# A change to a kernel

A Trainium2 kernel in raw Bass. Each change is traced through the code before it is run; then its result is given, and at the end why.

## The inputs

From the reference program:

~~~python
D_MODEL = 1024
BATCH = 1
SEQ = 2048
DEPTH = 1
DEC_BATCH = 8
DEC_SEQ = 4
PAST_LEN = 16384
PAGE_SIZE = 128
D_MIX = D_MODEL
GROUP_W = D_MIX // 4
N_HEADS = 4
HEAD_K = GROUP_W // N_HEADS
HEAD_V = GROUP_W // N_HEADS
GLA_RANK = 16
GATE_NORM = 16.0
CONV_W = 3
POOL_WINDOWS = (2, 4, 8, 16)
POOL_GROUP = GROUP_W // len(POOL_WINDOWS)
POOL_BUF = max(POOL_WINDOWS) - 1
N_META = 16
CHUNK = 16
EPS = 1e-6
COLS = (('a_q', GROUP_W), ('a_k', GROUP_W), ('a_v', GROUP_W), ('a_lr', GLA_RANK), ('a_z', GROUP_W),
        ('b_b', GROUP_W), ('b_c', GROUP_W), ('b_v', GROUP_W), ('b_z', GROUP_W),
        ('c_q', GROUP_W), ('c_f', GROUP_W), ('c_i', GROUP_W), ('c_z', GROUP_W),
        ('d_v', GROUP_W), ('d_z', GROUP_W))
D_IN = sum(w for _, w in COLS)
kernel_name = 'hymba_gla_conv_hgrn2_pool_step'
F32 = jnp.float32
_drawn_inputs = setup_inputs
def setup_inputs(seed: int = 0) -> dict:
    key = jax.random.key(seed)
    ks = jax.random.split(key, 19)
    def nrm(k, shape, scale):
        return jax.random.normal(k, shape, jnp.float32) * scale
    return {
        'x_prompt': nrm(ks[0], (BATCH, SEQ, D_MODEL), 1.0),
        'x_sample': nrm(ks[1], (DEC_BATCH, DEC_SEQ, D_MODEL), 1.0),
        'state_gla': nrm(ks[2], (DEPTH, DEC_BATCH, N_HEADS, HEAD_K, HEAD_V), 0.5),
        'state_conv': nrm(ks[3], (DEPTH, DEC_BATCH, CONV_W - 1, GROUP_W), 1.0),
        'state_hgrn': nrm(ks[4], (DEPTH, DEC_BATCH, N_HEADS, HEAD_K, HEAD_V), 0.5),
        'state_pool': nrm(ks[5], (DEPTH, DEC_BATCH, POOL_BUF, GROUP_W), 1.0),
        'meta_tokens': nrm(ks[6], (N_META, D_MODEL), 1.0),
        'norm_pre': 1.0 + nrm(ks[7], (DEPTH, D_MODEL), 0.1),
        'norm_post': 1.0 + nrm(ks[8], (DEPTH, D_MODEL), 0.1),
        'w_in': nrm(ks[9], (DEPTH, D_MODEL, D_IN), D_MODEL ** -0.5),
        'gla_w_a2': nrm(ks[10], (DEPTH, GLA_RANK, GROUP_W), GLA_RANK ** -0.5),
        'gla_b_a': nrm(ks[11], (DEPTH, GROUP_W), 0.1),
        'gla_norm': 1.0 + nrm(ks[12], (DEPTH, GROUP_W), 0.1),
        'conv_w': nrm(ks[13], (DEPTH, CONV_W, GROUP_W), CONV_W ** -0.5),
        'hgrn_gamma': nrm(ks[14], (DEPTH, GROUP_W), 1.0),
        'hgrn_norm': 1.0 + nrm(ks[15], (DEPTH, GROUP_W), 0.1),
        'pool_w': nrm(ks[16], (DEPTH, len(POOL_WINDOWS), POOL_GROUP, POOL_GROUP), POOL_GROUP ** -0.5),
        'pool_scale': 1.0 + nrm(ks[17], (DEPTH, GROUP_W), 0.1),
        'w_out': nrm(ks[18], (DEPTH, D_MIX, D_MODEL), D_MIX ** -0.5),
    }
def setup_inputs(seed=0):
    import zlib
    import numpy as np
    out = dict(_drawn_inputs(seed))
    spreads = {}
    factors = {}
    for name, (base, spread) in spreads.items():
        noise = np.random.default_rng([zlib.crc32(name.encode()), seed]).standard_normal(out[name].shape)
        drawn = base * np.exp(spread * noise) if base else spread * noise
        out[name] = __import__('jax').numpy.asarray(drawn.astype(out[name].dtype))
    for name, factor in factors.items():
        out[name] = (out[name] * factor).astype(out[name].dtype)
    return out
~~~

## The kernel

This version passes the check below. Parts that the changes do not touch are left out, as marked.

~~~python
from contextlib import ExitStack
import concourse.bass as bass
from concourse import mybir
F32 = mybir.dt.float32
F16 = mybir.dt.float16
BF16 = mybir.dt.bfloat16
U8 = mybir.dt.uint8
ACT = mybir.ActivationFunctionType
ALU = mybir.AluOpType
D = 1024
KD = D // 128
GW = 256
HK = 64
RANK = 16
SEQ = 2048
# ... lines 16 to 18 left out
TT = 256
CH = 128
NT = SEQ // TT
POOLB = 15
EPS = 1e-6
SH = 16.0
SW = 256.0
CS = 1.0 / (SH * SW)
OS = 1.0 / SW
# ... lines 28 to 30 left out
COL = dict(a_q=0, a_k=256, a_v=512, a_lr=768, a_z=784, b_b=1040, b_c=1296, b_v=1552, b_z=1808,
           c_q=2064, c_f=2320, c_i=2576, c_z=2832, d_v=3088, d_z=3344)
ORDER = ("c_q", "c_f", "a_q", "a_k", "a_z", "a_v", "c_i", "c_z", "d_v", "d_z", "b_b", "b_c", "b_v", "b_z")
# ... lines 34 to 55 left out
SIGNALS = dict(
# ... lines 57 to 67 left out
    yp=4, ss=2, yln=2, yr=2, yg=2, yo=2,
# ... lines 69 to 72 left out
def nth(name, i, k):
    if name in ("tcp", "tlc"):
        return 1 if i == 0 else 2
    if i == 0:
        return k
    return FIRST.get(name, SIGNALS[name]) + (i - 1) * SIGNALS[name] + k
# ... lines 79 to 88 left out
def program(nc, a, outs):
    ctx = ExitStack()
    with ctx:
        def sb(name, shape, dt=F32):
            return ctx.enter_context(nc.sbuf_tensor(name, shape, dt))
        def ps(name, cols=512):
# ... lines 95 to 98 left out
        wo_hi = sb("wo_hi", [128, KD, D], F16)
        wo_lo = sb("wo_lo", [128, KD, D], F16)
        H_hi = [sb(f"h_hi{n}", [128, KD * TT], F16) for n in range(2)]
        H_lo = [sb(f"h_lo{n}", [128, KD * TT], F16) for n in range(2)]
        m_hi = sb("m_hi", [128, KD * TT], F16)
        m_lo = sb("m_lo", [128, KD * TT], F16)
        XIN = sb("xin", [128, D])
        XRES = sb("xres", [128, D])
        gpost = sb("gpost", [128, D])
        G = [sb(f"G{n}", [128, 2, TT]) for n in range(3)]
        A = [sb(f"A{n}", [128, 4, CH]) for n in range(2)]
        VI = sb("VI", [128, 2, 2 * GW])
        S = [[sb(f"S{br}{n}", [128, 2, HK]) for n in range(2)] for br in range(2)]
        Q = [sb(f"Q{br}", [128, 2, TT]) for br in range(2)]
        K = [sb(f"K{br}", [128, 2, TT]) for br in range(2)]
        B = [sb(f"B{br}", [128, 2, TT]) for br in range(2)]
        X1, X3, X4 = (sb(f"X{n}", [128, 2, TT + 16]) for n in (1, 3, 4))
        X2 = sb("X2", [128, 2, TT])
# ... lines 117 to 119 left out
        eye = sb("eye", [128, CH], U8)
        masks0 = sb("masks0", [T0, 4 * 24 + T0], U8)
        keep = sb("keep", [128, TT], U8)
        keep0 = sb("keep0", [128, T0], U8)
        rcnt = sb("rcnt", [128, 2, META + 1])
        pw = sb("pw", [128, 2, 128])
        a2 = sb("a2", [2 * RANK + 1, GW])
        lrb = sb("lrb", [2 * RANK + 1, TT])
        seqm = sb("seqm", [T0, DB + 1])
        vec = sb("vec", [128, 6, 2])
# ... lines 130 to 136 stand in the diff
        V_G, V_PS, V_CW = 0, 2, 3
        pj = [ps("pj0"), ps("pj1")]
        SC = [ps("sc0"), ps("sc1")]
        M0, M1 = ps("m0"), ps("m1")
        op = ps("op", D)
        stage = [t[:, 2 * n:2 * n + 2, :].rearrange("p k n -> p (k n)").bitcast(F32)
                 .rearrange("p (k n) -> p k n", k=2) for t in (wo_hi, wo_lo) for n in range(4)]
        lr_stage = X1[:, 0, 0:KD * RANK].rearrange("p (k n) -> p k n", k=KD)
        tin = X4[:, :, :].rearrange("p j t -> p (j t)")
        TD = K[0][:, :, 64:64 + DB * POOLB].rearrange("p j (b w) -> p j b w", b=DB)
        TB = K[0][:, :, 192:192 + DB * 2].rearrange("p j (b w) -> p j b w", b=DB)
        tl = K[1][:, :, 64:112]
        SS = [t[:, :].bitcast(F32).rearrange("p (b j v) -> p b j v", b=DB, j=2) for t in (m_hi, m_lo)]
        KTS = [H_hi[0][:, 512 * (br + 1):512 * (br + 2)].bitcast(F32).rearrange("p (j n) -> p j n", j=2)
               for br in range(2)]
        h_first = [t[:, 0:KD * T0].rearrange("p (k t) -> p k t", k=KD) for t in (H_hi[0], H_lo[0])]
        m_first = (H_hi[0][:, 1536:1536 + KD * T0].rearrange("p (k t) -> p k t", k=KD),
                   H_lo[0][:, 512:512 + KD * T0].rearrange("p (k t) -> p k t", k=KD))
# ... lines 155 to 160 stand in the diff
            return [t[:, :].rearrange("p (k t) -> p k t", k=KD) for t in (H_hi[i % 2], H_lo[i % 2])]
        def m_of(i):
            if i == 0:
                return m_first
            return [t[:, :].rearrange("p (k t) -> p k t", k=KD) for t in (m_hi, m_lo)]
        def scaled(br, lv):
            return G[(7 * br + lv) % 3]
        eq_of = (X3, G[2])
        ke_of = (X4, G[0])
        def keys_of(i, br, rows):
            if i == 0:
                return KTS[br][0:rows, :, :]
            t = (X2, G[1])[br]
            return t[0:rows, :, :].rearrange("p c (j n) -> p (c j) n", j=2)
        s = {n: ctx.enter_context(nc.semaphore("s_" + n)) for n in SIGNALS}
# ... lines 176 to 182 stand in the diff
        for n in range(2):
            once["wold%d" % n] = ctx.enter_context(nc.semaphore("o_wold%d" % n))
        given, last = {}, {}
        def at(name, i, k):
            return s[name], nth(name, i, k)
        def give(eng, name, i, k):
            n = nth(name, i, k) - given.get(name, 0)
            assert n > 0, (name, i, k)
            given[name] = nth(name, i, k)
            last[eng.engine] = (s[name], given[name])
            return s[name], n
        def give1(eng, name):
            given["o_" + name] = given.get("o_" + name, 0) + 1
            last[eng.engine] = (once[name], given["o_" + name])
            return once[name], 1
        def own(eng):
            return last[eng.engine]
        def filled(i, name):
            return s["pj"], FILL[i, name] + 1
        def bank(i, name):
            return pj[FILL[i, name] % 2]
# ... lines 204 to 207 left out
        def seqs(t, at_, n, w, lo, hi):
            return t[:, :, at_:at_ + n * w].rearrange("p j (b w) -> p j b w", w=w)[:, :, :, lo:hi]
# ... lines 210 to 218 left out
        def _(sp):
            def load_x(i, c):
                if i == 0:
                    sp.dma_start(XIN[0:META, :], a["meta_tokens"]).then_inc(s["xin"], 16)
                    sp.dma_start(XIN[META:T0, :], a["x_sample"].rearrange("b t d -> (b t) d")).then_inc(s["xin"], 16)
                    return
                if c == 0:
                    sp.wait_ge(*at("xt", i - 1, 2 if i == 1 else 4))
                else:
                    sp.wait_ge(*at("xt", i, 2))
                sp.dma_start(XIN[:, :], a["x_prompt"][(i - 1) * TT + c * CH:(i - 1) * TT + c * CH + CH, :]
                             ).then_inc(s["xin"], 16)
            def load_res(i, c):
                if i == 0:
                    sp.wait_ge(once["wolo"], 2 * KD)
                    sp.dma_start(XRES[0:META, :], a["meta_tokens"]).then_inc(s["xre"], 16)
                    sp.dma_start(XRES[META:T0, :], a["x_sample"].rearrange("b t d -> (b t) d")).then_inc(s["xre"], 16)
                    return
                sp.wait_ge(*at("yst", i, 16 * c))
                sp.dma_start(XRES[:, :], a["x_prompt"][(i - 1) * TT + c * CH:(i - 1) * TT + c * CH + CH, :]
                             ).then_inc(s["xre"], 16)
            def store_y(i, c):
                sp.wait_ge(*at("yo", i, c + 1))
                if i == 0:
                    sp.dma_start(outs["y_sample"].rearrange("b t d -> (b t) d"), XRES[META:T0, :]).then_inc(s["yst"], 16)
                    return
                sp.dma_start(outs["y_prompt"][(i - 1) * TT + c * CH:(i - 1) * TT + c * CH + CH, :], XRES[:, :]
                             ).then_inc(s["yst"], 16)
            w_src = a["w_in"].rearrange("(k p) n -> p k n", p=128)
            def unit(u):
                g, k = u // 4, 2 * (u % 4)
                if u >= NSTAGE:
                    sp.wait_ge(once["whi"], 2 * (u - NSTAGE + 1))
                    sp.wait_ge(once["wlo"], 2 * (u - NSTAGE + 1))
                lo, hi = COL[ORDER[2 * g]], COL[ORDER[2 * g + 1]]
                if hi == lo + GW:
                    sp.dma_start(stage[u % NSTAGE], w_src[:, k:k + 2, lo:lo + 2 * GW]).then_inc(once["wld%d" % (u % NSTAGE)], 32)
# ... lines 256 to 266 left out
            sp.dma_start(tin[0:DB * POOLB, 0:GW], a["state_pool"].rearrange("b t c -> (b t) c")).then_inc(once["tin"], 16)
            sp.dma_start(tin[0:DB * 2, GW:2 * GW], a["state_conv"].rearrange("b t c -> (b t) c")).then_inc(once["tin"], 16)
# ... lines 269 to 292 left out
            sp.dma_start(gpost[:, :], a["norm_post"].unsqueeze(0).broadcast_to([128, D])).then_inc(once["gp"], 16)
            sp.dma_start(outs["pool_sample"][:, 0:POOLB - DS, :], a["state_pool"][:, DS:POOLB, :]).then_inc(once["sout"], 16)
            sp.wait_ge(s["tlc"], nth("tlc", 0, 1))
            sp.dma_start(outs["conv_sample"].rearrange("b t c -> (b t) c"), XIN[0:DB * 2, 0:GW]).then_inc(once["sout"], 16)
            sp.dma_start(outs["pool_sample"][:, POOLB - DS:POOLB, :], XIN[0:DB * DS, GW:2 * GW]).then_inc(once["sout"], 16)
            sp.wait_ge(once["sv"], 4)
            for br, name in enumerate(("gla_sample", "hgrn_sample")):
                for hh in range(2):
                    for j in range(2):
                        sp.dma_start(outs[name][:, 2 * j + hh, :, :].rearrange("b k v -> k b v"), half(SS[br], hh)[:, :, j, :]
                                     ).then_inc(once["svout"], 16)
            sp.wait_ge(once["su"], 4)
            for u in range(2 * KD):
                n, k, col = u % 2, u // 2, 512 * (u % 2)
                if u >= 2:
                    sp.wait_ge(once["wohi"], u - 1)
                    sp.wait_ge(once["wolo"], u - 1)
                sp.dma_start(wo_stage[n], a["w_out"][128 * k:128 * k + 128, col:col + 512]).then_inc(once["wold%d" % n], 16)
            load_res(0, 0)
            sp.wait_ge(once["sout"], 16 * 3)
            load_x(2, 0)
            store_y(0, 0)
            load_x(2, 1)
            for i in range(2, NT + 1):
                load_res(i - 1, 0)
                if i < NT:
                    load_x(i + 1, 0)
                store_y(i - 1, 0)
                load_res(i - 1, 1)
                store_y(i - 1, 1)
# ... lines 323 to 340 stand in the diff
        def level_parts(i, br, lv):
            h = LEVELS[lv]
            pre = (slice(None),) * (3 if i == 0 else 2)
            L, R = pre + (slice(0, h),), pre + (slice(h, 2 * h),)
            Gv, Bv, Qv, Kv = (split(x, i, lv)[0] for x in (scaled(br, lv), B[br], Q[br], K[br]))
            return Gv, Bv, Qv, Kv, L, R, pre + (slice(h - 1, h),)
        def exponents(i, br, lv):
            Gv, Bv, Qv, Kv, L, R, M = level_parts(i, br, lv)
# ... lines 349 to 352 left out
            if br == 0 and lv == 1:
                pool.wait_ge(*at("up", i, 0))
            if br == 0 and lv == 2 and i > 0:
                pool.wait_ge(*at("qt", i, 0))
# ... lines 357 to 360 left out
            pool.tensor_tensor(Gv[R], Bv[R], mid, ALU.subtract).then_inc(*give(pool, "gs", i, 2 * n + 1))
            pool.tensor_tensor(Gv[L], mid, Bv[L], ALU.subtract).then_inc(*give(pool, "gs", i, 2 * n + 2))
        def factors(i, br, lv):
            Gv, Bv, Qv, Kv, L, R, M = level_parts(i, br, lv)
            n = at_level(i, br, lv)
            if lv == levels(i)[0]:
                pool.wait_ge(*at("qc" if br else "q", i, 1))
                pool.wait_ge(*at("kc" if br else "k", i, 1))
            pool.wait_ge(*at("ge", i, n + 1))
            pool.tensor_tensor(Gv[R], Gv[R], Qv[R], ALU.mult).then_inc(*give(pool, "gm", i, 2 * n + 1))
            pool.tensor_tensor(Gv[L], Gv[L], Kv[L], ALU.mult).then_inc(*give(pool, "gm", i, 2 * n + 2))
        def key_exponents(i, br):
            g, b = ke_of[br], B[br]
            if br == 0:
                if i > 0:
                    pool.wait_ge(*at("mlo", i - 1, 3))
# ... lines 377 to 381 left out
            if i == 0:
                pool.tensor_tensor(g[:, :, 0:META], b[:, :, META - 1:META].broadcast_to([128, 2, META]),
                                   b[:, :, 0:META], ALU.subtract).then_inc(*give1(pool, "pool"))
# ... lines 385 to 393 left out
        def key_product(i, br):
# ... lines 395 to 398 left out
            pool.tensor_tensor(K[br][:, :, 0:T], K[br][:, :, 0:T], ke_of[br][:, :, 0:T],
                               ALU.mult).then_inc(*give(pool, "kh", i, br + 1))
        def sample_values(n):
            br, j = n // 2, n % 2
            if n:
                pool.wait_ge(once["su"], n)
# ... lines 405 to 409 left out
            m.then_inc(*give1(pool, "vx"))
        @block.gpsimd
        def _(_pool):
            for t in (A[0], A[1], pw):
                pool.memset(t[:], 0.0).then_inc(*give1(pool, "zero"))
            pool.wait_ge(*own(pool))
            pool.memset(lrb[2 * RANK:2 * RANK + 1, :], 1.0).then_inc(*give1(pool, "zero"))
# ... lines 417 to 445 left out
        def proj(i, name, js=(0, 1)):
# ... lines 447 to 450 left out
            if i == 0:
                pe.wait_ge(once["whi"], 8 * (col // (2 * GW) + 1))
                pe.wait_ge(once["wlo"], 8 * (col // (2 * GW) + 1))
# ... lines 454 to 499 left out
        def transpose_x(i, c):
# ... lines 501 to 508 left out
            for n in range(2):
# ... lines 510 to 512 left out
                m.then_inc(s["xt"], 1)
        def scores(i, br, lv):
            T, NC, C = dims(i)
            n = at_score(i, br, lv)
            if n or i:
                pe.wait_ge(*at("am", i, 2 * n))
            if lv < DIAG:
                pe.wait_ge(*at("gm", i, 2 * at_level(i, br, lv) + 2))
            for c in range(NC):
                for j in range(2):
                    for hh in range(2):
                        if lv < DIAG:
                            h, g = LEVELS[lv], scaled(br, lv)
                            w = split(g, i, lv)[1] if i == 0 else CH
                            L = half(g, hh)[:, j, c * CH:c * CH + w]
                            R = L.rearrange("p (b w) -> p b w", w=2 * h)[:, :, h:2 * h]
# ... lines 529 to 547 left out
        def updates(i, br):
# ... lines 549 to 559 left out
            m.then_inc(s["up"], 1)
        def attend(i, br):
            T, NC, C = dims(i)
            pe.wait_ge(*at("am", i, 2 * at_score(i, br, DIAG) + 2))
# ... lines 564 to 573 left out
        def recall(i, br):
            T, NC, C = dims(i)
            pe.wait_ge(*at("qt", i, br + 1))
# ... lines 577 to 587 left out
            for c in range(NC):
                pe.wait_ge(*at("st", i, 2 * br + c))
                for j in range(2):
                    for hh in range(2):
                        m = pe.matmul(half(M0, hh)[:, j * TT + c * CH:j * TT + c * CH + C], half(S[br][c], hh)[:, j, :],
                                      half(Q[br], hh)[:, j, c * CH:c * CH + C], start=False, stop=True, skip_group_check=True)
                m.then_inc(s["o"], 1)
        def pool_product(i):
            T, NC, C = dims(i)
            b = bank(i, "po")
# ... lines 598 to 601 left out
            for j in range(2):
                if i == 0:
                    pe.matmul(b[:, j * T:j * T + META], pw[:, j, :], X3[:, j, POOLB:POOLB + META], start=True, stop=True)
                    m = pe.matmul(b[:, j * T + META:j * T + T0].rearrange("p (b w) -> p b w", w=DS), pw[:, j, :],
                                  seqs(X3, 32, DB, POOLB + DS, POOLB, POOLB + DS)[:, j], start=True, stop=True)
                else:
                    m = pe.matmul(b[:, j * T:j * T + T], pw[:, j, :], X3[:, j, POOLB:POOLB + T], start=True, stop=True)
            m.then_inc(s["pj"], 1)
        def head_sums(i, br):
# ... lines 611 to 613 left out
            for j in range(2):
                m = pe.matmul(M1[:, j * TT:j * TT + T], bones[:, :], X3[:, j, 0:T], start=True, stop=True)
            m.then_inc(s["ns"], 1)
        def out_product(i, c, n):
            T, NC, C = dims(i)
            hi, lo = m_of(i)
            if n == 0:
                pe.wait_ge(*at("mlo", i, 4))
                if i == 0:
                    pe.wait_ge(once["wohi"], 2 * KD)
                    pe.wait_ge(once["wolo"], 2 * KD)
# ... lines 625 to 639 stand in the diff
            for j in range(2):
                pe.transpose(b[:, 128 * j:128 * j + DB * POOLB], tin[0:DB * POOLB, 128 * j:128 * j + 128],
                             ident[0:DB * POOLB, 0:DB * POOLB])
                m = pe.transpose(b[:, GW + 128 * j:GW + 128 * j + DB * 2], tin[0:DB * 2, GW + 128 * j:GW + 128 * j + 128],
                                 ident[0:DB * 2, 0:DB * 2])
            m.then_inc(s["pj"], 1)
        def tails_out(i):
            b = bank(i, "tails")
            fill_wait(i, "tails")
            if i == 0:
                pe.wait_ge(once["tl"], 2)
                todo = ((tl, 0, DB * 2, 0), (tl, DB * 2, DB * DS, GW))
            else:
                pe.wait_ge(*at("hz", i, 4))
                todo = ((tailB, 0, 2, 0), (tailD, 0, POOLB, GW))
            for t, lo, cols, col in todo:
                for j in range(2):
                    m = pe.transpose(b[0:cols, col + 128 * j:col + 128 * j + 128], t[:, j, lo:lo + cols], ident[:, :])
            m.then_inc(s["pj"], 1)
        def sample_updates(n):
            br, j = n // 2, n % 2
            pe.wait_ge(once["vx"], n + 1)
# ... lines 662 to 665 left out
            if n >= 2:
                pe.wait_ge(once["sv"], n - 1)
# ... lines 668 to 670 left out
            m.then_inc(once["su"], 1)
        @block.tensor
        def _(_pe):
# ... lines 674 to 715 left out
            for i in range(1, NT + 1):
# ... lines 717 to 745 left out
                out_product(i - 1, dims(i - 1)[1] - 1, 1)
# ... lines 747 to 767 left out
                    transpose_x(i + 1, 1)
                proj(i, "b_b")
                recall(i, 1)
                if i < NT:
                    low_rank(i + 1)
                else:
                    tails_out(i)
# ... lines 775 to 786 stand in the diff
            act.activation(out[:, :, 0:T], pair(bank(i, name), T), ACT.Copy, scale=scale).then_inc(*give(act, sem, i, k))
        def upper(u):
            g, k = u // 4, 2 * (u % 4)
            act.wait_ge(once["wld%d" % (u % NSTAGE)], 32 * (u // NSTAGE + 1))
            for n in range(2):
                act.activation(w_hi[:, k + n, 2 * GW * g:2 * GW * (g + 1)], stage[u % NSTAGE][:, n, :], ACT.Copy,
                               scale=gs[:, k + n:k + n + 1]).then_inc(*give1(act, "whi"))
        def w_out_upper(u):
            n, k, col = u % 2, u // 2, 512 * (u % 2)
            act.wait_ge(once["wold%d" % n], 16 * (u // 2 + 1))
            act.activation(wo_hi[:, k, col:col + 512], wo_stage[n], ACT.Copy, scale=SW).then_inc(*give1(act, "wohi"))
        def x_norm(i, c):
            T, NC, C = dims(i)
            act.wait_ge(*at("xin", i, 16 * (c + 1) if i else 32))
            if i == 1:
                act.wait_ge(*at("qc", 0, 1))
            elif i and c == 0:
                act.wait_ge(*at("up", i - 1, 1))
            elif i:
                act.wait_ge(*at("gz", i - 1, 2))
            act.wait_ge(*own(act))
            act.activation(junk[0:C, :], XIN[0:C, :], ACT.Square, accum_out=sx[0:C, c:c + 1]).then_inc(*give(act, "ssx", i, c + 1))
            act.wait_ge(*own(act))
            act.activation(sx[0:C, c:c + 1], sx[0:C, c:c + 1], ACT.Ln, scale=1.0 / D,
                           bias=cst[0:C, 0:1]).then_inc(*give(act, "rln", i, c + 1))
            act.wait_ge(*own(act))
            act.activation(sx[0:C, c:c + 1], sx[0:C, c:c + 1], ACT.Exp, scale=-0.5).then_inc(*give(act, "rs", i, c + 1))
        def x_hi(i, c):
            T, NC, C = dims(i)
            if i >= 2 and c == 0:
                act.wait_ge(*filled(i - 2, "c_z"))
                if i == 2:
                    act.wait_ge(*at("yp", 0, 2))
                    act.wait_ge(once["su"], 4)
            for n in range(2):
                act.wait_ge(*at("xt", i, 2 * c + n + 1))
                act.activation(h_of(i)[0][:, 4 * n:4 * n + 4, c * CH:c * CH + C],
                               op[:, 512 * n:512 * n + 512].rearrange("p (k t) -> p k t", k=4)[:, :, 0:C],
                               ACT.Copy).then_inc(*give(act, "hhi", i, 2 * c + n + 1))
        def low_rank_out(i):
# ... lines 827 to 830 left out
            act.activation(lrb[0:2 * RANK, 0:T], bank(i, "lr")[0:2 * RANK, 0:T], ACT.Copy, scale=CS).then_inc(*give(act, "lr", i, 1))
        def alpha_log(i):
# ... lines 833 to 839 left out
            act.activation(E, pair(bank(i, "la"), T), ACT.Abs).then_inc(*give(act, "lab", i, 1))
            act.wait_ge(*own(act))
            act.activation(E, E, ACT.Exp, scale=-1.0).then_inc(*give(act, "lex", i, 1))
            act.wait_ge(*own(act))
            act.activation(E, E, ACT.Ln, bias=1.0).then_inc(*give(act, "llg", i, 1))
        def forget_log(i):
# ... lines 846 to 848 left out
            act.activation(E, E, ACT.Exp, scale=-1.0).then_inc(*give(act, "fex", i, 1))
            act.wait_ge(*own(act))
            act.activation(E, E, ACT.Ln, bias=1.0).then_inc(*give(act, "flg", i, 1))
        def forget_key(i):
            T, NC, C = dims(i)
            act.wait_ge(*at("kcs", i, 1))
            act.activation(K[1][:, :, 0:T], K[1][:, :, 0:T], ACT.Exp).then_inc(*give(act, "kc", i, 1))
        def query_log(i):
# ... lines 857 to 859 left out
            act.activation(E, E, ACT.Exp, scale=-1.0).then_inc(*give(act, "qex", i, 1))
            act.wait_ge(*own(act))
            act.activation(E, E, ACT.Ln, bias=1.0).then_inc(*give(act, "qlg", i, 1))
        def query_sigmoid(i):
# ... lines 864 to 866 left out
            act.activation(E, E, ACT.Exp).then_inc(*give(act, "qsg", i, 1))
# ... lines 868 to 874 left out
        def values_out(i, c):
            T, NC, C = dims(i)
            act.wait_ge(*filled(i, "vi%d" % c))
            if i == 1:
                act.wait_ge(once["vx"], 4)
            if i and c == 0:
                act.wait_ge(*at("o", i, 0))
            act.activation(VI[0:C, c, :], bank(i, "vi%d" % c)[0:C, :], ACT.Copy, scale=CS).then_inc(*give(act, "vi", i, c + 1))
        def level_exp(i, br, lv):
# ... lines 884 to 887 left out
            act.activation(g, g, ACT.Exp, scale=SCALE[br]).then_inc(*give(act, "ge", i, n + 1))
        def decays(i, br):
            T, NC, C = dims(i)
            act.wait_ge(*at("bsc", i, br + 1))
            if br == 0:
                if i:
                    act.wait_ge(*at("mlo", i - 1, 4))
            else:
                act.wait_ge(*at("sc", i, 2 * at_score(i, 1, 4) + 2))
            act.activation(eq_of[br][:, :, 0:T], B[br][:, :, 0:T], ACT.Exp, scale=SCALE[br]).then_inc(*give(act, "eq", i, br + 1))
            ends = B[br][:, :, META - 1:T0:DS] if i == 0 else B[br][:, :, CH - 1:TT:CH]
            if i == 1:
                act.wait_ge(once["sdec"], 4 * (br + 1))
            if i:
                act.wait_ge(*at("st", i - 1, dims(i - 1)[1] * (br + 1)))
            act.activation(dec[br][:, :, 0:9 if i == 0 else 2], ends, ACT.Exp, scale=SCALE[br]).then_inc(*give(act, "dc", i, br + 1))
        def key_decays(i, br):
# ... lines 905 to 907 left out
            act.activation(g, g, ACT.Exp, scale=SCALE[br]).then_inc(*give(act, "ke", i, br + 1))
        def keys_out(i, br):
            T, NC, C = dims(i)
            act.wait_ge(*at("kt", i, br + 1))
            if br == 0:
                act.wait_ge(*at("qc", i, 1))
            act.wait_ge(*own(act))
            act.activation(keys_of(i, br, C), M1[0:C, 0:256 * NC].rearrange("p (n k) -> p n k", k=128),
                           ACT.Copy).then_inc(*give(act, "kte", i, br + 1))
        def pooling_values(i):
# ... lines 918 to 920 left out
            if i:
                act.wait_ge(*at("mg", i - 1, 4))
                act.activation(X1[:, :, POOLB:POOLB + T], P, ACT.Copy, scale=CS).then_inc(*give(act, "ud", i, 1))
                return
            act.wait_ge(once["wlr"], 2)
            act.activation(X1[:, :, POOLB:POOLB + META], P[:, :, 0:META], ACT.Copy, scale=CS).then_inc(*give1(act, "act"))
# ... lines 927 to 930 left out
        def square(i, br):
# ... lines 932 to 935 left out
            else:
                act.wait_ge(*at("mlo", i, 2))
            act.activation(X3[:, :, 0:T], M0[:, :].rearrange("p (j t) -> p j t", j=2)[:, :, 0:T],
                           ACT.Square).then_inc(*give(act, "sq", i, br + 1))
        def inv_rms(i, br):
            T, NC, C = dims(i)
            act.wait_ge(*at("ns", i, br + 1))
            act.activation(X3[:, :, 0:T], M1[:, :].rearrange("p (j t) -> p j t", j=2)[:, :, 0:T], ACT.Ln,
                           scale=1.0 / HK, bias=cst[:, 0:1]).then_inc(*give(act, "nl", i, br + 1))
            act.wait_ge(*own(act))
            act.activation(X3[:, :, 0:T], X3[:, :, 0:T], ACT.Exp, scale=-0.5).then_inc(*give(act, "nr", i, br + 1))
        def gate_in(i, n):
# ... lines 948 to 950 left out
            elif n == 2:
                act.wait_ge(*at("cv", i, 6))
                act.wait_ge(*at("hz", i, 4))
                if i == 0:
                    act.wait_ge(once["tl"], 2)
# ... lines 956 to 958 left out
        def gate_log(i, n):
# ... lines 960 to 962 left out
            act.activation(E, E, ACT.Exp, scale=-1.0).then_inc(*give(act, "zex", i, n + 1))
            act.wait_ge(*own(act))
            act.activation(E, E, ACT.Ln, bias=1.0).then_inc(*give(act, "zlg", i, n + 1))
        def gate_sigmoid(i, n):
# ... lines 967 to 969 left out
            act.activation(E, E, ACT.Exp).then_inc(*give(act, "zsg", i, n + 1))
        def mix_hi(i, n):
# ... lines 972 to 974 left out
            if n == 0 and i == 1:
                act.wait_ge(once["svout"], 16 * 8)
            elif n == 0 and i:
                act.wait_ge(*at("yp", i - 1, 4))
            act.activation(m_of(i)[0][:, k:k + 2, :], X[:, :, 0:T], ACT.Copy).then_inc(*give(act, "mhi", i, n + 1))
        def conv_gate(i):
            act.wait_ge(*at("mlo", i, 1))
            evac(i, "b_c", X4, "bc", 1)
# ... lines 983 to 995 stand in the diff
            act.wait_ge(*own(act))
            act.activation(sy[0:C, c:c + 1], sy[0:C, c:c + 1], ACT.Ln, scale=1.0 / D,
# ... lines 998 to 1009 stand in the diff
            act.preload_act_table_set("natural_log_exp_and_others")
            act.wait_ge(once["cst"], 1)
            act.wait_ge(once["wlr"], 1)
            act.activation(w_lr[:, :, 0:RANK], lr_stage, ACT.Copy).then_inc(*give1(act, "wlrh"))
            x_norm(0, 0)
            x_hi(0, 0)
# ... lines 1016 to 1018 left out
            b = bank(0, "tin")
            for j in range(2):
                act.activation(TD[:, j, :, :], b[:, 128 * j:128 * j + DB * POOLB].rearrange("p (b w) -> p b w", b=DB), ACT.Copy)
                m = act.activation(TB[:, j, :, :], b[:, GW + 128 * j:GW + 128 * j + DB * 2].rearrange("p (b w) -> p b w", b=DB),
                                   ACT.Copy)
# ... lines 1024 to 1161 left out
                gate_log(i, 2)
                if i < NT:
                    alpha_log(i + 1)
                inv_rms(i, 1)
                gate_sigmoid(i, 2)
                mix_hi(i, 2)
            gate_in(NT, 3)
# ... lines 1169 to 1176 stand in the diff
            for n in range(2):
                col = slice(2 * GW * g, 2 * GW * (g + 1))
                dve.scalar_tensor_tensor(w_lo[:, k + n, col], stage[u % NSTAGE][:, n, :], gs[:, k + n:k + n + 1],
                                         w_hi[:, k + n, col], ALU.mult, ALU.subtract).then_inc(*give1(dve, "wlo"))
        def w_out_lower(u):
            n, k, col = u % 2, u // 2, 512 * (u % 2)
            dve.wait_ge(once["wohi"], u + 1)
            dve.scalar_tensor_tensor(wo_lo[:, k, col:col + 512], wo_stage[n], SW, wo_hi[:, k, col:col + 512], ALU.mult,
                                     ALU.subtract).then_inc(*give1(dve, "wolo"))
        def x_scale(i, c):
            T, NC, C = dims(i)
            dve.wait_ge(*at("rs", i, c + 1))
            dve.tensor_scalar(XIN[0:C, :], XIN[0:C, :], sx[0:C, c:c + 1], SH, ALU.mult, ALU.mult).then_inc(*give(dve, "xn", i, c + 1))
        def x_lo(i, c):
            T, NC, C = dims(i)
            hi, lo = h_of(i)
            for n in range(2):
                dve.wait_ge(*at("hhi", i, 2 * c + n + 1))
                dve.tensor_tensor(lo[:, 4 * n:4 * n + 4, c * CH:c * CH + C],
                                  op[:, 512 * n:512 * n + 512].rearrange("p (k t) -> p k t", k=4)[:, :, 0:C],
                                  hi[:, 4 * n:4 * n + 4, c * CH:c * CH + C], ALU.subtract).then_inc(*give(dve, "hlo", i, 2 * c + n + 1))
        def alpha_sum(i):
# ... lines 1199 to 1201 left out
            dve.scalar_tensor_tensor(E, pair(bank(i, "la"), T), 0.0, E, ALU.min, ALU.subtract).then_inc(*give(dve, "lls", i, 1))
# ... lines 1203 to 1215 left out
        def forget_in(i):
# ... lines 1217 to 1221 left out
            if i == 1:
                dve.wait_ge(*filled(0, "tails"))
            dve.tensor_scalar(z, pair(bank(i, "c_f"), T), CS, None, ALU.mult).then_inc(*give(dve, "zf", i, 1))
# ... lines 1225 to 1227 left out
            dve.scalar_tensor_tensor(E, z, -1.0, z, ALU.mult, ALU.max).then_inc(*give(dve, "fab", i, 1))
# ... lines 1229 to 1236 left out
        def query_in(i):
# ... lines 1238 to 1241 left out
            dve.tensor_scalar(z, pair(bank(i, "c_q"), T), CS, None, ALU.mult).then_inc(*give(dve, "cqe", i, 1))
            dve.wait_ge(*own(dve))
            dve.scalar_tensor_tensor(E, z, -1.0, z, ALU.mult, ALU.max).then_inc(*give(dve, "qab", i, 1))
# ... lines 1245 to 1249 left out
        def query_silu(i):
# ... lines 1251 to 1253 left out
            dve.scalar_tensor_tensor(z, z, HK ** -0.5, E, ALU.mult, ALU.mult).then_inc(*give(dve, "qc", i, 1))
        def copy_scores(i, br, lv):
            T, NC, C = dims(i)
            n = at_score(i, br, lv)
            for hh in range(2):
# ... lines 1259 to 1276 left out
                m.then_inc(*give(dve, "am", i, 2 * n + hh + 1))
        def query_decay(i, br):
# ... lines 1279 to 1281 left out
            dve.tensor_tensor(Q[br][:, :, 0:T], Q[br][:, :, 0:T], eq_of[br][:, :, 0:T], ALU.mult).then_inc(*give(dve, "qt", i, br + 1))
        def states(i, br, c):
            T, NC, C = dims(i)
            dve.wait_ge(*at("up", i, br + 1))
# ... lines 1286 to 1313 left out
        def pooling(i):
            T, NC, C = dims(i)
            L = LD0 if i == 0 else T + POOLB
# ... lines 1317 to 1337 left out
            for n, (hh, j, src, w) in enumerate(((0, 0, X3, 2), (1, 0, X4, 4), (0, 1, X3, 8), (1, 1, X4, 16))):
                out, win, u = half(X3, hh)[:, j, 15:L], half(src, hh)[:, j, 15:L], half(X1, hh)[:, j, 15:L]
                if i == 0:
                    m = META + 1
                    dve.tensor_tensor(out[:, 0:m], win[:, 0:m], half(rcnt, hh)[:, j, :], ALU.mult).then_inc(*give1(dve, "pd0"))
                    dve.wait_ge(*own(dve))
                    dve.tensor_tensor(out[:, 0:m], out[:, 0:m], u[:, 0:m], ALU.subtract).then_inc(*give1(dve, "dve"))
# ... lines 1345 to 1348 left out
            if i == 0:
# ... lines 1350 to 1352 left out
                m.then_inc(*give1(dve, "tl"))
# ... lines 1354 to 1364 left out
        def convolution(i):
            T, NC, C = dims(i)
            L = LB0 if i == 0 else T + 2
            P = pair(bank(i, "b_v"), T)
            dve.wait_ge(*own(dve))
            if i == 0:
                dve.memset(X1[:, :, 0:2], 0.0).then_inc(*give1(dve, "dve"))
# ... lines 1372 to 1376 left out
            if i == 0:
                dve.scalar_tensor_tensor(X1[:, :, 2:2 + META], P[:, :, 0:META], CS, X4[:, :, 0:META], ALU.mult, ALU.mult
                                         ).then_inc(*give1(dve, "dve"))
# ... lines 1380 to 1384 left out
            else:
                dve.scalar_tensor_tensor(X1[:, :, 2:2 + T], P, CS, X4[:, :, 0:T], ALU.mult, ALU.mult).then_inc(*give(dve, "ub", i, 1))
# ... lines 1387 to 1396 left out
            if i == 0:
                dve.tensor_copy(tl[:, :, 0:16].rearrange("p j (b w) -> p j b w", w=2), seqs(X1, 18, DB, 2 + DS, 4, 6)
                                ).then_inc(*give1(dve, "tl"))
            dve.tensor_copy(tailB[:, :, :], X1[:, :, META:META + 2] if i == 0 else X1[:, :, T:T + 2]).then_inc(*give(dve, "hz", i, 4))
        def conv_out(i):
# ... lines 1402 to 1405 left out
            if i == 0:
                dve.scalar_tensor_tensor(X4[:, :, 0:META], P[:, :, 0:META], CS, X4[:, :, 0:META], ALU.mult, ALU.mult
                                         ).then_inc(*give1(dve, "dve"))
# ... lines 1409 to 1413 left out
            else:
                dve.scalar_tensor_tensor(X4[:, :, 0:T], P, CS, X4[:, :, 0:T], ALU.mult, ALU.mult).then_inc(*give(dve, "bb", i, 1))
# ... lines 1416 to 1422 left out
        def gate_abs(i, n):
# ... lines 1424 to 1428 left out
            elif n == 0:
                dve.wait_ge(*at("ss", i - 1, 2))
            dve.wait_ge(*own(dve))
            dve.scalar_tensor_tensor(X2[:, :, 0:T], z, -1.0, z, ALU.mult, ALU.max).then_inc(*give(dve, "zab", i, n + 1))
# ... lines 1433 to 1437 left out
        def gate(i, n):
# ... lines 1439 to 1442 left out
            dve.tensor_tensor(X1[:, :, 0:T], X1[:, :, 0:T], X2[:, :, 0:T], ALU.mult).then_inc(*give(dve, "gz", i, n + 1))
            dve.wait_ge(*own(dve))
            dve.tensor_tensor(X, X, X1[:, :, 0:T], ALU.mult).then_inc(*give(dve, "mg", i, n + 1))
        def mix_lo(i, n):
# ... lines 1447 to 1449 left out
            hi, lo = m_of(i)
            dve.tensor_tensor(lo[:, k:k + 2, :], X[:, :, 0:T], hi[:, k:k + 2, :], ALU.subtract).then_inc(*give(dve, "mlo", i, n + 1))
        def y_out(i, c):
            T, NC, C = dims(i)
            dve.wait_ge(*at("yr", i, c + 1))
            if i == 0:
                dve.wait_ge(once["gs"], 2)
            dve.scalar_tensor_tensor(op[0:C, :], op[0:C, :], sy[0:C, c:c + 1], gpost[0:C, :], ALU.mult, ALU.mult
                                     ).then_inc(*give(dve, "yg", i, c + 1))
# ... lines 1459 to 1464 stand in the diff
            dve.wait_ge(once["gpre"], 16)
            dve.tensor_scalar(gs[:, :], gs[:, :], SW, None, ALU.mult).then_inc(*give1(dve, "gs"))
            dve.wait_ge(once["lrw"], 16)
            dve.wait_ge(*own(dve))
            dve.tensor_tensor(lr_stage, lr_stage, gs[:, :].unsqueeze(2).broadcast_to([128, KD, RANK]), ALU.mult
                              ).then_inc(*give1(dve, "wlr"))
            dve.wait_ge(once["wlrh"], 1)
            dve.wait_ge(*own(dve))
            dve.tensor_tensor(w_lr[:, :, RANK:2 * RANK], lr_stage, w_lr[:, :, 0:RANK], ALU.subtract).then_inc(*give1(dve, "wlr"))
# ... lines 1474 to 1529 left out
            dve.tensor_scalar(gpost[:, :], gpost[:, :], OS, None, ALU.mult).then_inc(*give1(dve, "gs"))
# ... lines 1531 to 1604 left out
                    alpha_sum(i + 1)
                gate_min(i, 2)
                normalise(i, 1)
                gate(i, 2)
                mix_lo(i, 2)
            gate_abs(NT, 3)
# ... lines 1611 to 1618 stand in the diff
         ("hgrn_prompt", (4, HK, HK), (1, 1, 4, HK, HK)), ("pool_prompt", (POOLB, GW), (1, 1, POOLB, GW)),
         ("gla_sample", (DB, 4, HK, HK), (1, DB, 4, HK, HK)), ("conv_sample", (DB, 2, GW), (1, DB, 2, GW)),
         ("hgrn_sample", (DB, 4, HK, HK), (1, DB, 4, HK, HK)), ("pool_sample", (DB, POOLB, GW), (1, DB, POOLB, GW)))
def constants():
    import numpy as np
    p = np.arange(128)
    heads = (p[:, None] // HK == p[None, :] // HK)
# ... lines 1626 to 1630 left out
    for lv, h in enumerate(LEVELS):
        masks[:, 64 * lv:64 * lv + 64] = level_mask(h, CH)
    masks0 = np.zeros((T0, 4 * 24 + T0), np.uint8)
    for n, h in enumerate(LEVELS[3:]):
# ... lines 1635 to 1637 left out
    keep = np.ones((128, TT), np.uint8)
    keep[:, ::CH] = 0
# ... lines 1640 to 1643 left out
    for g, w in enumerate((2, 4, 8, 16)):
# ... lines 1645 to 1653 left out
def kernel(**inputs):
# ... lines 1655 to 1659 left out
    def add(name, x):
# ... lines 1661 to 1668 left out
    rows = [np.asarray(inputs[name])[0].reshape(-1, GW) for name in ("gla_norm", "hgrn_norm", "pool_scale", "conv_w")]
# ... lines 1670 to 1674 left out
    outs = {name: nc.dram_tensor("out_" + name, shape, F32, kind="ExternalOutput").ap() for name, shape, _ in _OUTS}
# ... lines 1676 to 1678 left out
~~~

## The check

Each version is built for the chip and then run in the instruction-level simulator with its race detector on. The run must end, and the outputs must be finite and agree with the reference within bounds. A version can fail by a data race, a semaphore race, a deadlock, NaN or inf, wrong values, a read of memory that it has not written, or a refusal by the build. The simulator fills memory that was never written with NaN and refuses most reads of bytes that still belong to an earlier tile. The race detector takes semaphore waits and drains, with what follows from them, as order. Queue order serves between TensorE's matmuls and transposes, except in the row-tile case below; on another engine it does not order a compute instruction's write after an earlier compute instruction's read, whatever the distance. It also counts as data races, when nothing orders them, two engines on one PSUM bank and 32-partition quadrant, reads included; two matmuls from different row tiles of one tiling mode into one bank and quadrant; and two Pool instructions in which different Q7 cores both read or both write the same 16 partitions, the cores being counted from each operand's start partition. A wait on an engine's compute instruction covers its earlier compute instructions. Most reads of SBUF or PSUM bytes last written under another tensor's name are refused, padding included.

## Change 1, to the kernel above

~~~diff
--- before.py
+++ after.py
@@ -130,7 +130,7 @@
         gs = sb("gs", [128, KD])
         cst = sb("cst", [128, 1])
         sx = sb("sx", [128, 2])
-        sy = sb("sy", [128, 2])
+        sy = sb("sy", [128, 6])
         dec = [sb(f"dec{br}", [128, 2, 9]) for br in range(2)]
         tailB = sb("tailB", [128, 2, 2])
         tailD = sb("tailD", [128, 2, POOLB])
@@ -155,6 +155,8 @@
         own_v = [XRES[0:T0, 512 * n:512 * n + 512] for n in range(2)]
         wo_stage = [XRES[:, 512 * n:512 * n + 512] for n in range(2)]
         junk = X2[:, :, :].rearrange("p j t -> p (j t)").bitcast(BF16)
+        def tails_at(i):
+            return XIN if i == 0 else G[2][:, :, :].rearrange("p j t -> p (j t)")
         def h_of(i):
             if i == 0:
                 return h_first
@@ -176,7 +178,7 @@
         s["pj"] = ctx.enter_context(nc.semaphore("s_pj"))
         once = {n: ctx.enter_context(nc.semaphore("o_" + n)) for n in (
             "ident", "bones", "gpre", "lrw", "tin", "const", "pw", "smp", "zero", "cst", "gs", "wlr", "wlrh", "gp",
-            "whi", "wlo", "wohi", "wolo", "sdec", "vx", "su", "sv", "svout", "tl", "sout", "fin", "pd0",
+            "whi", "wlo", "wohi", "wolo", "ylast", "sdec", "vx", "su", "sv", "svout", "tl", "sout", "fin", "pd0",
             "act", "dve", "pool")}
         for n in range(NSTAGE):
             once["wld%d" % n] = ctx.enter_context(nc.semaphore("o_wld%d" % n))
@@ -323,18 +325,22 @@
                 if i < NT:
                     load_x(i + 1, 1)
             load_res(NT, 0)
+            sp.wait_ge(*at("xt", NT, 4))
+            sp.dma_start(XIN[:, :], a["x_prompt"][SEQ - CH:SEQ, :]).then_inc(s["xre"], 16)
             sp.wait_ge(s["tlc"], nth("tlc", NT, 1))
-            sp.dma_start(outs["conv_prompt"], XIN[0:2, 0:GW]).then_inc(once["fin"], 16)
-            sp.dma_start(outs["pool_prompt"], XIN[0:POOLB, GW:2 * GW]).then_inc(once["fin"], 16)
+            sp.dma_start(outs["conv_prompt"], tails_at(NT)[0:2, 0:GW]).then_inc(once["fin"], 16)
+            sp.dma_start(outs["pool_prompt"], tails_at(NT)[0:POOLB, GW:2 * GW]).then_inc(once["fin"], 16)
             sp.wait_ge(*at("st", NT, 4))
             for br, name in enumerate(("gla_prompt", "hgrn_prompt")):
                 for hh in range(2):
                     for j in range(2):
                         sp.dma_start(outs[name][2 * j + hh, :, :], half(S[br][0], hh)[:, j, :]).then_inc(once["fin"], 16)
-            store_y(NT, 0)
-            load_res(NT, 1)
-            store_y(NT, 1)
-            sp.wait_ge(s["yst"], nth("yst", NT, 32))
+            for c in range(2):
+                for n in range(2):
+                    sp.wait_ge(once["ylast"], 2 * c + n + 1)
+                    sp.dma_start(outs["y_prompt"][(NT - 1) * TT + c * CH:(NT - 1) * TT + c * CH + CH, 512 * n:512 * n + 512],
+                                 (XRES, XIN)[c][:, 512 * n:512 * n + 512]).then_inc(s["yst"], 16)
+            sp.wait_ge(s["yst"], nth("yst", NT, 64))
             sp.wait_ge(once["sout"], 16 * 3)
             sp.wait_ge(once["svout"], 16 * 8)
             sp.wait_ge(once["fin"], 16 * 10)
@@ -625,15 +631,31 @@
                     pe.wait_ge(once["sv"], 4)
                 elif c == 1:
                     pe.wait_ge(*at("yo", i, 1))
-                elif i < NT:
+                else:
                     pe.wait_ge(*at("hlo", i + 1, 4))
-                else:
-                    pe.wait_ge(*at("yo", i - 1, 2))
             for p, (x, w) in enumerate(((hi, wo_hi), (hi, wo_lo), (lo, wo_hi))):
                 for k in range(KD):
                     m = pe.matmul(op[0:C, 512 * n:512 * n + 512], x[:, k, c * CH:c * CH + C],
                                   w[:, k, 512 * n:512 * n + 512], start=(p == 0 and k == 0), stop=(p == 2 and k == KD - 1))
             m.then_inc(s["yp"], 1)
+        def last_bank(c, n):
+            return SC[n][:, :] if c else op[:, 512 * n:512 * n + 512]
+        def out_section(sec):
+            hi, lo = m_of(NT)
+            k0 = (6, 0, 2, 4)[sec]
+            if sec == 0:
+                pe.wait_ge(*at("yo", NT - 1, 2))
+                pe.wait_ge(*at("am", NT, SIGNALS["am"]))
+            pe.wait_ge(*at("mlo", NT, sec + 1))
+            for c in range(2):
+                for n in range(2):
+                    for p, (x, w) in enumerate(((hi, wo_hi), (hi, wo_lo), (lo, wo_hi))):
+                        for k in (k0, k0 + 1):
+                            m = pe.matmul(last_bank(c, n), x[:, k, c * CH:c * CH + CH], w[:, k, 512 * n:512 * n + 512],
+                                          start=(sec == 0 and p == 0 and k == k0),
+                                          stop=(sec == 3 and p == 2 and k == k0 + 1))
+                    if sec == 3:
+                        m.then_inc(s["yp"], 1)
         def tails_in():
             b = bank(0, "tin")
             pe.wait_ge(once["tin"], 32)
@@ -775,12 +797,13 @@
                 proj(i, "b_z")
                 if i < NT:
                     log_alpha(i + 1)
+                else:
+                    out_section(0)
                 head_sums(i, 1)
                 proj(i, "c_z")
-            out_product(NT, 0, 0)
-            out_product(NT, 0, 1)
-            out_product(NT, 1, 0)
-            out_product(NT, 1, 1)
+            out_section(1)
+            out_section(2)
+            out_section(3)
         def evac(i, name, out, sem, k, scale=CS):
             T, NC, C = dims(i)
             act.wait_ge(*filled(i, name))
@@ -983,13 +1006,10 @@
         def y_norm(i, c):
             T, NC, C = dims(i)
             act.wait_ge(*at("yp", i, 2 * (c + 1)))
-            if i < NT:
-                if c == 0 and i:
-                    act.wait_ge(*at("qc", i + 1, 1))
-                else:
-                    act.wait_ge(*at("up", i + 1, 1))
+            if c == 0 and i:
+                act.wait_ge(*at("qc", i + 1, 1))
             else:
-                act.wait_ge(*at("gz", NT, 4))
+                act.wait_ge(*at("up", i + 1, 1))
             act.wait_ge(*own(act))
             act.activation(junk[0:C, :], op[0:C, :], ACT.Square, scale=OS,
                            accum_out=sy[0:C, c:c + 1]).then_inc(*give(act, "ss", i, c + 1))
@@ -998,12 +1018,31 @@
                            bias=cst[0:C, 0:1]).then_inc(*give(act, "yln", i, c + 1))
             act.wait_ge(*own(act))
             act.activation(sy[0:C, c:c + 1], sy[0:C, c:c + 1], ACT.Exp, scale=-0.5).then_inc(*give(act, "yr", i, c + 1))
+        def last_norm(c):
+            for n in range(2):
+                act.wait_ge(*at("yp", NT, 2 * c + n + 1))
+                if c == 0 and n == 0:
+                    act.wait_ge(*at("gz", NT, 4))
+                act.wait_ge(*own(act))
+                act.activation(junk[:, 0:512], (SC[n][:, :] if c else op[:, 512 * n:512 * n + 512]), ACT.Square, scale=OS,
+                               accum_out=sy[:, 2 + 2 * c + n:3 + 2 * c + n]).then_inc(*give1(act, "act"))
+            act.wait_ge(*own(act))
+            act.activation(sy[:, c:c + 1], sy[:, 2 + 2 * c:3 + 2 * c], ACT.Identity,
+                           bias=sy[:, 3 + 2 * c:4 + 2 * c]).then_inc(*give(act, "ss", NT, c + 1))
+            act.wait_ge(*own(act))
+            act.activation(sy[:, c:c + 1], sy[:, c:c + 1], ACT.Ln, scale=1.0 / D, bias=cst[:, 0:1]
+                           ).then_inc(*give(act, "yln", NT, c + 1))
+            act.wait_ge(*own(act))
+            act.activation(sy[:, c:c + 1], sy[:, c:c + 1], ACT.Exp, scale=-0.5).then_inc(*give(act, "yr", NT, c + 1))
         def tails_store(i):
             act.wait_ge(*filled(i, "tails"))
-            act.wait_ge(*at("xt", max(i, 1), 4))
-            b = bank(i, "tails")
+            if i == 0:
+                act.wait_ge(*at("xt", 1, 4))
+            else:
+                act.wait_ge(*at("qt", i, 2))
+            b, t = bank(i, "tails"), tails_at(i)
             for n, rows in ((0, DB * 2 if i == 0 else 2), (1, DB * DS if i == 0 else POOLB)):
-                m = act.activation(XIN[0:rows, GW * n:GW * n + GW], b[0:rows, GW * n:GW * n + GW], ACT.Copy)
+                m = act.activation(t[0:rows, GW * n:GW * n + GW], b[0:rows, GW * n:GW * n + GW], ACT.Copy)
             m.then_inc(*give(act, "tlc", i, 1))
         @block.scalar
         def _(_act):
@@ -1169,8 +1208,8 @@
             gate_log(NT, 3)
             gate_sigmoid(NT, 3)
             mix_hi(NT, 3)
-            y_norm(NT, 0)
-            y_norm(NT, 1)
+            last_norm(0)
+            last_norm(1)
         def lower(u):
             g, k = u // 4, 2 * (u % 4)
             dve.wait_ge(once["whi"], 2 * u + 2)
@@ -1459,6 +1498,15 @@
             dve.wait_ge(*at("xre", i, 16 * (c + 1) if i else 32))
             dve.wait_ge(*own(dve))
             dve.tensor_tensor(XRES[0:C, :], op[0:C, :], XRES[0:C, :], ALU.add).then_inc(*give(dve, "yo", i, c + 1))
+        def last_out(c):
+            R = XIN if c else XRES
+            dve.wait_ge(*at("yr", NT, c + 1))
+            dve.wait_ge(*at("xre", NT, 16 * (c + 1)))
+            for n in range(2):
+                b, cols = (SC[n][:, :] if c else op[:, 512 * n:512 * n + 512]), slice(512 * n, 512 * n + 512)
+                dve.scalar_tensor_tensor(b, b, sy[:, c:c + 1], gpost[:, cols], ALU.mult, ALU.mult).then_inc(*give1(dve, "dve"))
+                dve.wait_ge(*own(dve))
+                dve.tensor_tensor(R[:, cols], b, R[:, cols], ALU.add).then_inc(*give1(dve, "ylast"))
         @block.vector
         def _(_dve):
             dve.memset(cst[:, 0:1], EPS).then_inc(*give1(dve, "cst"))
@@ -1611,8 +1659,8 @@
             gate_min(NT, 3)
             gate(NT, 3)
             mix_lo(NT, 3)
-            y_out(NT, 0)
-            y_out(NT, 1)
+            last_out(0)
+            last_out(1)
 _INS = ("x_prompt", "x_sample", "state_gla", "state_conv", "state_hgrn", "state_pool", "meta_tokens", "norm_post", "w_in", "pool_w", "w_out")
 _OUTS = (("y_prompt", (SEQ, D), (1, SEQ, D)), ("y_sample", (DB, DS, D), (DB, DS, D)),
          ("gla_prompt", (4, HK, HK), (1, 1, 4, HK, HK)), ("conv_prompt", (2, GW), (1, 1, 2, GW)),
~~~

### Trace

1. The hunks in order.
 - `sy` grows from [128, 2] to [128, 6], 16 bytes per partition.
 - `tails_at(i)` is XIN for 0 and a flat view of `G[2]` otherwise.
 - A semaphore `ylast` is added.
 - SP: after `load_res(NT, 0)` comes a wait on `xt` and a DMA of the last 128 rows into XIN, counted on `s["xre"]`. The tails then leave from `G[2]`, and y leaves in four half-width stores.
 - PE: `out_product` loses its NT branch. `out_section(0..3)` accumulates four sections into `op` (c=0) and `SC[0]`, `SC[1]` (c=1). Section 0 sits before `head_sums(NT, 1)`.
 - ACT: `y_norm` loses its NT branch, `last_norm` is added, and `tails_store` gets new waits.
 - DVE: `last_out` replaces `y_out` for NT.

2. Accumulation groups. Four banks are used, two of `op` and two of `SC`. In each bank only section 0, p=0, k=k0 has `start`. With k0 = 6, 0, 2, 4 and k0+1, each of k = 0..7 comes once for each of the three products. Do the values arrive in that order? The loop projects `b_z` before `c_z`, `gate_in` with n=2 waits on `cv`, and `gate_in(NT, 3)` follows the loop. So the third mix is the convolution (k=2, 3) and the fourth the HGRN branch (k=4, 5), which agrees with `(6, 0, 2, 4)[sec]`. The lines setting k in `mix_hi` are left out. `mlo` sec+1 also covers `mhi`, which `mix_lo` reads.

3. Are the banks free at section 0? `op` was last used by `y_out(NT-1, 1)`, and `pe.wait_ge(*at("yo", NT - 1, 2))` covers it. `SC` is freed by the wait on the full `am` count. Whether `updates` uses those banks too is in lines left out; `recall(NT, 1)` has by then waited for `st` only up to NT 3, which does not show the c=1 part of that product read. No printed line writes `op` or `SC` later at NT.

4. Can section 0 hang PE before `head_sums(NT, 1)`? It needs mlo 1, which precedes `conv_gate` (`act.wait_ge(*at("mlo", i, 1))`), and am and yo from earlier work. None of those comes from `head_sums` for br 1 or from `c_z` in the printed lines. DVE's place for `y_out(NT-1, 1)` is left out; no printed line shows a cycle.

5. Tails in `G[2]`. ACT waits for `qt` NT 2. That is `query_decay` of br 1, which reads `eq_of[1] = G[2]`. Before that, `decays` waited on `sc` for the br 1 levels, so PE's reads of the scaled level data are over. Later NT work uses `ke_of[1] = G[0]` and `keys_of` in `G[1]`. PE issues `tails_out` after `recall(NT, 1)`, which has the same `qt` wait, so the wait adds no cycle. SP reads the rows ACT wrote, after `tlc`. The width 2*256 = 512 fits the two 256-column copies.

6. XIN for the second residual. Its last users are `x_norm(NT, 1)`, `x_scale(NT, 1)` and the transposes, chained through `rs`, `xn` and `xt`. `sp.wait_ge(*at("xt", NT, 4))` closes the overwrite. The NT tails no longer write XIN, so the buffer is this DMA's alone.

7. `last_norm`. `junk` lies over X2; `gz` NT 4 covers the last X2 read. The accumulators land in sy columns 2..5, and `own(act)` precedes each use. Is overwriting sy[:, 0] ordered after `y_out(NT-1, 0)` read it? PE waited for yo NT-1 2 before section 0, and ACT waits on yp NT, so it is. The Trainium skill's ScalarE page says cheap functions such as identity are filler in every table set, so Identity is available. ACT squares one `op` bank while PE fills other banks, and DVE starts on a bank only after `yr`, so no bank is shared at one time.

8. The `xre` counts. The base is n0 = nth("xre", NT, 0). `load_res(NT, 0)` waits for yst NT 0, which is every earlier y store, then issues XRES <- x rows with +16. SP next waits only for `xt` NT 4, then issues XIN <- x rows with `.then_inc(s["xre"], 16)`. Does anything make the first DMA land before the second is issued? The transposes behind `xt` NT 4 belong to the input of tile NT and run during PE's iteration NT-1. They have no link to the XRES load. SP itself never waits on `xre`.

9. The consumer is `dve.wait_ge(*at("xre", NT, 16 * (c + 1)))`. For c=0 this is n0+16, for c=1 n0+32. The value n0+16 can come from the XRES load's 16, from the XIN load's 16, or from a mixture of both. The Trainium skill's DMA page warns of exactly this: two DMAs in flight on one semaphore let a later DMA's early engine completions fill an earlier one's count, and issue from one queue does not order them. So the c=0 wait has increments from two unordered sources that can meet it, and it does not prove that XRES has landed.

10. Was the old sequence protected? `load_res(NT, 1)` came after `store_y(NT, 0)` and a wait on `yst`, whose store waited for yo NT 1, which followed DVE's wait at n0+16. So the second increment could not exist before the first wait had passed. That ordering went with the removed lines. Other printed pairs either wait for the total (`xin` 32 for tile 0, `tin` 32) or use separate semaphores (`wold0`, `wold1`).

11. The remaining stores. The four y stores share `yst`, but only their total, 64, is awaited. `fin` is 2 + 8 = 10 DMAs, matching 16 * 10. `ylast` values 1..4 come from DVE alone, in order, and each store touches only its own 512 columns.

12. Weighing. Banks (those of `updates` apart), accumulation, tails and norms close on printed lines. One fault remains: the intermediate `xre` wait with two unordered DMAs on one semaphore. It lies in the program's order, whatever the timing. On a real schedule both loads would probably land long before DVE reaches `last_out`, so values would come out right and the detector is what would object. It should do so at the semaphore, a wait that different increments can meet. The unprotected XRES read is the data-race side of the same fault and ranks behind it. The forecast is a semaphore race.

Verdict before the run: it fails with a semaphore race (chance of passing: 13 in 100).

### Result

The version failed with a semaphore race.

~~~text
SemaphoreRace: DVE (I-15353) waits for semaphore $101 s_xre >= 272, which can be met by SP (I-308) (incremented it to 272) and also by SP (I-310) (incremented it to 288): on hardware the wait may pass after either.
~~~

## Trying a fix

Steps 8 to 10 found this fault: I-308 is the `load_res(NT, 0)` load, I-310 the XIN load, and 272 is DVE's c=0 target. A repair must order the second increment after the first; an `xre` wait on SP does so without another semaphore.

~~~diff
--- before.py
+++ after.py
@@ -327,4 +327,5 @@
             load_res(NT, 0)
             sp.wait_ge(*at("xt", NT, 4))
+            sp.wait_ge(*at("xre", NT, 16))
             sp.dma_start(XIN[:, :], a["x_prompt"][SEQ - CH:SEQ, :]).then_inc(s["xre"], 16)
             sp.wait_ge(s["tlc"], nth("tlc", NT, 1))
~~~

SP issues the XIN load only after the XRES load has brought `xre` to 272, so the increment to 288 follows those that DVE's wait counts. The new wait depends only on a DMA already issued and adds no cycle. Separate XIN and XRES buffers and the early second load remain. The remaining risk is a fault hidden behind this one, in the `SC` banks or the `G[2]` tails, whose neighbouring lines are partly left out. Chance of passing: 88 in 100.

The patched version passed the check.

The run confirms that SP's wait cures the fault in the simulator; the patched version was not run on a chip. The wait gives up the overlap of the two residual loads and also holds back the tail stores that follow on SP. The try says too much in "A repair must order the second increment after the first": an own semaphore for the XIN load, awaited in `last_out` at c=1, needs no such order and would have kept that overlap. The change's other hunks passed only together.

## Why change 1 failed

Two DMAs in flight on one semaphore let one fill the other's count; the rule is on the DMA page of the Trainium skill. By that page a chip could be harmed too: DVE could add stale XRES rows. How likely that timing is: not run.

The trace in hindsight. Steps 8 to 10 decided it.

Step 10 is false in "Other printed pairs either wait for the total": the `xin` loads of tiles 1 to 8 share a semaphore with intermediate waits, and are kept apart because the c=1 load waits for `xt` i 2 and the next tile's c=0 load for `xt` i 4.

Step 3 is false in "No printed line writes `op` or `SC` later at NT": `out_section` and then `last_out` (`scalar_tensor_tensor(b, b, ...)`) write them, in order behind `yp` and `yr`.

Step 6 says too much in "the buffer is this DMA's alone": `last_out(1)` also writes XIN (`R = XIN if c else XRES`), in order behind its `xre` wait.

Step 5 says too much in "PE's reads of the scaled level data are over": the `sc` wait in `decays` names `at_score(i, 1, 4)`, level 4 of br 1, which `scaled` puts in `G[2]`; it does not cover levels 5 and 6, which `scaled` would put in `G[0]` and `G[1]`. The tails need only `G[2]`.

Steps 2, 3 and 4 leaned on left-out lines (k in `mix_hi`, banks of `updates`, place of `y_out`). The patched version keeps those lines and passed, which settles these for the simulator.

To carry over. When two DMAs share a semaphore and a wait counts only the first, check that this wait must have passed, or the first DMA must have landed, before the second can be issued; a removed store may have carried that order. With separate semaphores, or where every wait counts both, no such order is needed.
